# A change to a kernel

A Trainium2 kernel in Tile. Each change is traced through the code before it is run; then its result is given, and at the end why.

## The inputs

From the reference program:

~~~python
D_MODEL = 1024
BATCH = 1
SEQ = 512
DEPTH = 2
HEAD_DIM = 64
ROT_DIM = HEAD_DIM // 4
ROPE_THETA = 500000.0
DIFF_HEADS = 4
DIFF_VDIM = 2 * HEAD_DIM
DIFF_QK_WIDTH = DIFF_HEADS * 2 * HEAD_DIM
DIFF_V_WIDTH = DIFF_HEADS * DIFF_VDIM
DIL_HEADS = 8
DIL_WIDTH = DIL_HEADS * HEAD_DIM
DIL_PATTERNS = ((128, 1), (512, 4), (2048, 16))
RNN_WIDTH = D_MODEL
LRU_BLOCKS = 16
LRU_BLOCK = RNN_WIDTH // LRU_BLOCKS
LRU_C = 8.0
CONV_WIDTH = 4
N_BRANCHES = 3
Q_BLOCK = 128
MEM_TOKENS = 256
XATTN_HEADS = 4
XATTN_HEAD_DIM = D_MODEL // XATTN_HEADS
FFN_HIDDEN = -(-8 * D_MODEL // (3 * 256)) * 256
DEEPNORM_ALPHA = (2 * DEPTH) ** 0.25
DEEPNORM_BETA = (8 * DEPTH) ** -0.25
LN_EPS = 1e-5
IN_SPLITS = (DIFF_QK_WIDTH, DIFF_QK_WIDTH, DIFF_V_WIDTH, RNN_WIDTH, RNN_WIDTH,
             DIL_WIDTH, DIL_WIDTH, DIL_WIDTH, N_BRANCHES * D_MODEL)
IN_WIDTH = sum(IN_SPLITS)
kernel_name = "hybrid_diffattn_rglru_dilated_deepnorm"
_drawn_inputs = setup_inputs
def setup_inputs(seed: int = 0) -> dict:
    key = jax.random.key(seed)
    ks = iter(jax.random.split(key, 32))
    nrm = lambda shape, scale: jax.random.normal(next(ks), shape, jnp.float32) * scale
    L, D = DEPTH, D_MODEL
    u = jax.random.uniform(next(ks), (L, RNN_WIDTH), jnp.float32, minval=0.9, maxval=0.999)
    p = u ** (1.0 / LRU_C)
    lru_lambda = jnp.log(p) - jnp.log1p(-p)
    return {
        "x": nrm((BATCH, SEQ, D), 1.0),
        "mem": nrm((BATCH, MEM_TOKENS, D), 1.0),
        "w_in": nrm((L, D, IN_WIDTH), D ** -0.5),
        "lam_qk": nrm((L, 4, HEAD_DIM), 0.1),
        "diff_subln": 1.0 + nrm((L, DIFF_VDIM), 0.05),
        "conv_w": nrm((L, CONV_WIDTH, RNN_WIDTH), CONV_WIDTH ** -0.5),
        "conv_b": nrm((L, RNN_WIDTH), 0.01),
        "gate_w": nrm((L, 2, LRU_BLOCKS, LRU_BLOCK, LRU_BLOCK), LRU_BLOCK ** -0.5),
        "gate_b": nrm((L, 2, RNN_WIDTH), 0.01),
        "lru_lambda": lru_lambda,
        "w_br_a": nrm((L, DIFF_V_WIDTH, D), DIFF_V_WIDTH ** -0.5),
        "w_br_b": nrm((L, RNN_WIDTH, D), RNN_WIDTH ** -0.5),
        "w_br_c": nrm((L, DIL_WIDTH, D), DIL_WIDTH ** -0.5),
        "w_out": nrm((L, D, D), D ** -0.5 * DEEPNORM_BETA),
        "ln1_g": 1.0 + nrm((L, D), 0.02),
        "ln1_b": nrm((L, D), 0.02),
        "xq": nrm((L, D, D), D ** -0.5),
        "xkv": nrm((L, D, 2 * D), D ** -0.5),
        "xo": nrm((L, D, D), D ** -0.5 * DEEPNORM_BETA),
        "ln2_g": 1.0 + nrm((L, D), 0.02),
        "ln2_b": nrm((L, D), 0.02),
        "w_up": nrm((L, D, 2 * FFN_HIDDEN), D ** -0.5),
        "w_down": nrm((L, FFN_HIDDEN, D), FFN_HIDDEN ** -0.5 * DEEPNORM_BETA),
        "ln3_g": 1.0 + nrm((L, D), 0.02),
        "ln3_b": nrm((L, D), 0.02),
    }
def setup_inputs(seed=0):
    import zlib
    import numpy as np
    out = dict(_drawn_inputs(seed))
    spreads = {}
    factors = {'diff_subln': 5.267, 'conv_b': 6.954, 'gate_b': 64.0}
    for name, (base, spread) in spreads.items():
        noise = np.random.default_rng([zlib.crc32(name.encode()), seed]).standard_normal(out[name].shape)
        drawn = base * np.exp(spread * noise) if base else spread * noise
        out[name] = __import__('jax').numpy.asarray(drawn.astype(out[name].dtype))
    for name, factor in factors.items():
        out[name] = (out[name] * factor).astype(out[name].dtype)
    return out
~~~

## The kernel

This version passes the check below.

~~~python
import math
from contextlib import ExitStack
import numpy as np
import concourse.bass as bass
import concourse.tile as tile
from concourse import mybir
from concourse.masks import make_identity
from concourse._compat import with_exitstack
F32 = mybir.dt.float32
F32R = mybir.dt.float32r
AF = mybir.ActivationFunctionType
ALU = mybir.AluOpType
AX = mybir.AxisListType
P = 128
D = 1024
S = 512
L = 2
MEM = 256
HID = 2816
NT = S // P
KT = D // P
ALPHA = (2 * L) ** 0.25
LN_EPS = 1e-5
COEF = 0.5 / ALPHA
EPS_LN = LN_EPS / (ALPHA * ALPHA)
GROUPS = ((0, 12), (12, 10))
OFF_AQ, OFF_AK, OFF_AV, OFF_RX, OFF_RG, OFF_CQ, OFF_CK, OFF_CV, OFF_GL = (
    0, 512, 1024, 1536, 2560, 3584, 4096, 4608, 5120)
NEG = -1.0e30
NCOLS = 65
class Step:
    def __init__(self, kind, chunks, **kw):
        self.kind = kind
        self.chunks = chunks
        self.act = None
        self.post = None
        self.pre = None
        self.need = ()
        self.pairs = 3
        self.__dict__.update(kw)
def make_program():
    chunks, steps = [], []
    def ch(name, l, k0, nk, c0, nc_):
        chunks.append((name, l, k0, nk, c0, nc_))
        return len(chunks) - 1
    def tile_step(name, l, c0, act, post, n0=0, n1=S, **kw):
        c = ch(name, l, 0, KT, c0, P)
        st = Step("a", [c], act=act, post=post, nk=KT, ncol=P, off=0, n0=n0, n1=n1, **kw)
        steps.append(st)
        return st
    def group(name, l, k0, nk, c0, act, post, pairs, tokens=NT, needs=None, pre=None):
        cs = [ch(name, l, k0 + 2 * k, 2, c0, 512) for k in range(nk // 2)]
        for t in range(tokens):
            st = Step("b", cs, act=act, post=post + (t,), t=t, pairs=pairs)
            if needs:
                st.need = tuple(n.format(t=t) for n in needs)
            if pre and t == 0:
                st.pre = pre
            steps.append(st)
    for l in range(L):
        def a_heads(h0, h1):
            for h in range(h0, h1):
                tile_step("w_in", l, OFF_AQ + P * h, "x", ("rope", l, "A", h, 0), pairs=6)
                tile_step("w_in", l, OFF_AK + P * h, "x", ("rope", l, "A", h, 1), pairs=6)
        if l == 0:
            a_heads(0, 2)
            group("w_in", l, 0, KT, OFF_AV, "x", ("v", l, "A"), 6)
            a_heads(2, 4)
        else:
            group("w_in", l, 0, KT, OFF_AV, "x", ("v", l, "A"), 6,
                  needs=("x%d_3_{t}" % (l - 1),))
            a_heads(0, 4)
        def c_pair(u):
            tile_step("w_in", l, OFF_CQ + P * u, "x", ("rope", l, "C", u, 0))
            tile_step("w_in", l, OFF_CK + P * u, "x", ("rope", l, "C", u, 1))
        def gates(br, *ns):
            for n in ns:
                tile_step("w_in", l, OFF_GL + {"A": 0, "B": D, "C": 2 * D}[br] + P * n, "x",
                          ("gate", l, br, n))
        def project(br, n):
            c = ch({"A": "w_br_a", "C": "w_br_c"}[br], l, 0, 4, P * n, 2 * P)
            for m in (0, 1):
                steps.append(Step("a", [c], act="o" + br, post=("merge", l, br, n + m), nk=4,
                                  ncol=2 * P, off=P * m, n0=0, n1=S, need=("o%s%d" % (br, l),)))
        group("w_in", l, 0, KT, OFF_CV, "x", ("v", l, "C"), 6)
        gates("A", *range(KT))
        c_pair(0)
        gates("C", 0)
        c_pair(1)
        project("A", 0)
        project("A", 2)
        c_pair(2)
        project("A", 4)
        project("A", 6)
        c_pair(3)
        for n in range(KT):
            st = tile_step("w_in", l, OFF_RX + P * n, "x", ("rx", l, n))
            if n == 0:
                st.pre = ("gw", l)
            tile_step("w_in", l, OFF_RG + P * n, "x", ("rg", l, n))
            if n < KT - 1:
                gates("C", n + 1)
            if n in (3, 4, 5, 7):
                project("C", {3: 0, 4: 2, 5: 4, 7: 6}[n])
        for n in range(KT):
            tile_step("w_in", l, OFF_GL + D + P * n, "x", ("gate", l, "B", n))
        for n in range(KT):
            tile_step("w_br_b", l, P * n, "oB", ("merge", l, "B", n), need=("oB%d" % l,),
                      pre=("mem", l) if n == 5 else None)
        for kt in range(2):
            tile_step("xkv", l, P * kt, "mem", ("memk", l, kt), n0=0, n1=MEM, pairs=5)
        for h in range(2):
            group("w_out", l, 0, KT, 512 * h, "m", ("ln", l, 1, h), 5,
                  needs=("m%d" % l,))
        for kt in range(2, KT):
            tile_step("xkv", l, P * kt, "mem", ("memk", l, kt), n0=0, n1=MEM, pairs=5)
        group("xkv", l, 0, KT, D, "mem", ("memv", l, 0), 6, tokens=2)
        for kt in range(KT):
            tile_step("xq", l, P * kt, "x", ("xq", l, kt), pairs=4,
                      need=tuple("x%d_1_%d" % (l, t) for t in range(NT)))
        group("xkv", l, 0, KT, D + 512, "mem", ("memv", l, 1), 5, tokens=2)
        for h in range(2):
            group("xo", l, 0, KT, 512 * h, "ox", ("ln", l, 2, h), 6,
                  needs=("ox%d_{t}" % l,))
        for gi, (j0, nj) in enumerate(GROUPS):
            if gi == 0:
                cs = [ch("w_up", l, 0, KT, HID * (i % 2) + P * (i // 2), P) for i in range(4)]
                for hf in range(2):
                    for i in range(4):
                        steps.append(Step(
                            "a", [cs[i]], act="x", nk=KT, ncol=P, off=0,
                            n0=256 * hf, n1=256 * hf + 256, bank="up%d" % i,
                            post=("up", l, i // 2, i % 2) if hf else None, pairs=6,
                            need=("x%d_2_%d" % (l, 2 * hf), "x%d_2_%d" % (l, 2 * hf + 1))))
            for j in range(j0 + (2 if gi == 0 else 0), j0 + nj):
                tile_step("w_up", l, P * j, "x", ("up", l, j, 0), pairs=6)
                tile_step("w_up", l, HID + P * j, "x", ("up", l, j, 1), pairs=6)
            for h in range(2):
                group("w_down", l, j0, nj, 512 * h, "h",
                      ("ln", l, 3, h) if gi else ("acc", l, h), 7)
    return chunks, steps
@with_exitstack
def kernel_body(
    ctx: ExitStack,
    tc: tile.TileContext,
    x_in: bass.AP,
    xT_in: bass.AP,
    memT_in: bass.AP,
    wts: bass.AP,
    cols_in: bass.AP,
    gw_in: bass.AP,
    lam_in: bass.AP,
    lnp_in: bass.AP,
    tabs_in: bass.AP,
    out: bass.AP,
):
    nc = tc.nc
    chunks, steps = make_program()
    NCH = len(chunks)
    cp = ctx.enter_context(tc.tile_pool(name="cp", bufs=1))
    big = ctx.enter_context(tc.tile_pool(name="big", bufs=1))
    psp = ctx.enter_context(tc.tile_pool(name="psp", bufs=1, space=bass.MemoryType.PSUM))
    ctx.enter_context(tc.manual_schedule())
    count = [0]
    def nm(s):
        count[0] += 1
        return "%s_%d" % (s, count[0])
    def a4(s, shape, dt=F32):
        return big.tile([P] + shape, dt, tag="a4", name=nm(s), bufs=37)
    def t2(s, width=S):
        return big.tile([P, width], F32, tag="t2", name=nm(s), bufs=16)
    def t2r(s):
        return big.tile([P, S], F32R, tag="t2", name=nm(s), bufs=16)
    def small(s):
        return big.tile([P, 16], F32, tag="sm", name=nm(s), bufs=24)
    def bank(s="ps"):
        return psp.tile([P, 512], F32, tag="bank", name=nm(s), bufs=8)
    def f(ap):
        return ap.bitcast(F32)
    V, A, G, T = nc.vector, nc.scalar, nc.gpsimd, nc.tensor
    def const(s, shape):
        return cp.tile([P] + shape, F32, tag=s, name=s)
    x_res = [const("x%d" % t, [D]) for t in range(NT)]
    tabs = const("tabs", [4, S])
    ropeC, ropeS, maskA, maskC = (tabs[:, i, :] for i in range(4))
    ident = const("ident", [P])
    cols = const("cols", [L, NCOLS])
    hb = const("hb", [L, 16])
    sp4 = const("sp4", [L, KT])
    nsp4 = const("nsp4", [L, KT])
    gain = const("gain", [L])
    neglam = const("neglam", [L])
    expo = const("expo", [1])
    def conv_w(l, k, n):
        return cols[:, l, k * 8 + n:k * 8 + n + 1]
    def conv_b(l, n):
        return cols[:, l, 32 + n:33 + n]
    last_use = [0] * NCH
    first_use = [None] * NCH
    for s, st in enumerate(steps):
        for c in st.chunks:
            last_use[c] = s
            if first_use[c] is None:
                first_use[c] = s
    raws, hi, lo = {}, {}, {}
    ptr = {"raw": 0, "split": 0}
    RAW_AHEAD = 3
    def load_raw():
        c = ptr["raw"]
        if c >= NCH:
            return
        raws[c] = a4("raw", [1024])
        nc.sync.dma_start(raws[c], wts[c])
        ptr["raw"] += 1
    def split_chunk(s):
        c = ptr["split"]
        while ptr["raw"] <= c:
            load_raw()
        h, lw, raw = a4("whi", [1024], F32R), a4("wlo", [1024], F32R), raws.pop(c)
        A.copy(h, raw)
        V.tensor_tensor(lw, raw, f(h), ALU.subtract)
        hi[c], lo[c] = h, lw
        ptr["split"] += 1
    def refill(s, pairs, limit):
        n = 0
        while ptr["split"] < NCH and n < limit:
            done = sum(1 for c in hi if last_use[c] <= s)
            if len(hi) - done >= pairs:
                break
            split_chunk(min(s, len(steps) - 1))
            n += 1
        for c in [c for c in hi if last_use[c] <= s]:
            del hi[c], lo[c]
        while ptr["raw"] < min(NCH, ptr["split"] + RAW_AHEAD):
            load_raw()
    acts = {}
    done = {}
    active, queue, fresh, arriving = [], [], [], []
    def mark(k):
        done[k] = done.get(k, 0) + 1
    goals = {}
    for l in range(L):
        goals["oA%d" % l] = goals["oC%d" % l] = 16
        goals["oB%d" % l] = KT
        goals["m%d" % l] = KT
        for t in range(NT):
            goals["ox%d_%d" % (l, t)] = 4
    def met(k):
        return done.get(k, 0) >= goals.get(k, 1)
    def step_side(g):
        try:
            next(g)
            return True
        except StopIteration:
            return False
    def advance():
        for g in list(active):
            if not step_side(g):
                active.remove(g)
        for _ in range(2 if queue and queue[0][0] == "x" else 1):
            if queue:
                g = queue.pop(0)[1]
                if step_side(g):
                    active.append(g)
        active.extend(fresh)
        fresh.clear()
        queue.extend(arriving)
        arriving.clear()
    def new_act(name, n):
        acts[name] = [(a4(name + "h", [2, S], F32R), a4(name + "l", [2, S], F32R))
                      for _ in range((n + 1) // 2)]
        return acts[name]
    def act_of(name, kt):
        h, lw = acts[name][kt // 2]
        return h[:, kt % 2, :], lw[:, kt % 2, :]
    def scores(sc, qk, c, i, w):
        qh, ql, kk = qk
        r = slice(64 * c, 64 * c + 64)
        T.matmul(sc[:, :w], qh[:, c, i * P:(i + 1) * P], kk[:, c, :w], start=True, stop=False)
        T.matmul(sc[:, :w], ql[r, i * P:(i + 1) * P], kk[r, c, :w], start=False, stop=True)
    def attn_a(l, h, i, qk):
        w = (i + 1) * P
        st = small("st")
        pr = [t2("pr"), t2("pr")]
        for c in range(2):
            sc = bank("sc")
            scores(sc, qk, c, i, w)
            V.tensor_tensor_reduce(pr[c][:, :w], sc[:, :w], maskA[:, (3 - i) * P:], -0.125, -NEG,
                                   ALU.add, ALU.min, st[:, c:c + 1])
        for c in range(2):
            A.activation(pr[c][:, :w], pr[c][:, :w], AF.Exp, scale=-1.0, bias=st[:, c:c + 1],
                         accum_out=st[:, 2 + c:3 + c])
        yield
        V.reciprocal(st[:, 4:6], st[:, 2:4])
        V.tensor_scalar(st[:, 6:7], st[:, 5:6], neglam[:, l:l + 1], None, ALU.mult)
        V.tensor_scalar(pr[0][:, :w], pr[0][:, :w], st[:, 4:5], None, ALU.mult)
        V.scalar_tensor_tensor(pr[0][:, :w], pr[1][:, :w], st[:, 6:7], pr[0][:, :w],
                               ALU.mult, ALU.add)
        yield
        tp = bank("tp")
        for j in range(i + 1):
            T.transpose(tp[:, j * P:(j + 1) * P], pr[0][:, j * P:(j + 1) * P], ident)
        wT = t2("wT")
        A.copy(wT[:, :w], tp[:, :w])
        yield
        o = bank("o")
        for j in range(i + 1):
            T.matmul(o[:, :P], wT[:, j * P:(j + 1) * P], acts["vA"][j][:, h * P:(h + 1) * P],
                     start=(j == 0), stop=(j == i))
        on = t2("on")
        A.activation(on[:, P:2 * P], o[:, :P], AF.Square, scale=1.0 / math.sqrt(P),
                     accum_out=st[:, 7:8])
        V.tensor_scalar(st[:, 8:9], st[:, 7:8], LN_EPS, None, ALU.add)
        G.tensor_tensor(st[:, 9:10], st[:, 8:9], expo, ALU.pow)
        V.tensor_scalar(on[:, :P], o[:, :P], st[:, 9:10], None, ALU.mult)
        yield
        ot = bank("ot")
        T.transpose(ot[:, :P], on[:, :P], ident)
        dh, dl = (a[:, i * P:(i + 1) * P] for a in act_of("oA", h))
        A.activation(dh, ot[:, :P], AF.Copy, scale=gain[:, l:l + 1])
        V.scalar_tensor_tensor(dl, ot[:, :P], gain[:, l:l + 1], f(dh), ALU.mult, ALU.subtract)
        mark("oA%d" % l)
    def attn_c(l, u, i, qk):
        w = (i + 1) * P
        st = small("st")
        pr = [t2("pr"), t2("pr")]
        for c in range(2):
            sc = bank("sc")
            scores(sc, qk, c, i, w)
            V.tensor_tensor_reduce(pr[c][:, :w], sc[:, :w], maskC[:, (3 - i) * P:], -0.125, -NEG,
                                   ALU.add, ALU.min, st[:, c:c + 1])
        for c in range(2):
            A.activation(pr[c][:, :w], pr[c][:, :w], AF.Exp, scale=-1.0, bias=st[:, c:c + 1],
                         accum_out=st[:, 2 + c:3 + c])
        yield
        V.reciprocal(st[:, 4:6], st[:, 2:4])
        for c in range(2):
            V.tensor_scalar(pr[c][:, :w], pr[c][:, :w], st[:, 4 + c:5 + c], None, ALU.mult)
        yield
        wT = [t2("wT"), t2("wT")]
        for c in range(2):
            tp = bank("tp")
            for j in range(i + 1):
                T.transpose(tp[:, j * P:(j + 1) * P], pr[c][:, j * P:(j + 1) * P], ident)
            A.copy(wT[c][:, :w], tp[:, :w])
        yield
        o = bank("o")
        for c in range(2):
            for j in range(i + 1):
                T.matmul(o[64 * c:64 * c + 64, :P],
                         acts["vC"][j][:, (2 * u + c) * 64:(2 * u + c + 1) * 64],
                         wT[c][:, j * P:(j + 1) * P], start=(j == 0), stop=(j == i))
        dh, dl = (a[:, i * P:(i + 1) * P] for a in act_of("oC", u))
        A.copy(dh, o[:, :P])
        V.tensor_tensor(dl, o[:, :P], f(dh), ALU.subtract)
        mark("oC%d" % l)
    def attn_x(l, h, i, q):
        st = small("st")
        sc = bank("sc")
        for k in range(2):
            T.matmul(sc[:, :MEM], q[:, k, i * P:(i + 1) * P],
                     acts["mk"][h // 2][:, 2 * (h % 2) + k, :], start=(k == 0), stop=(k == 1))
        pr = t2("pr")
        V.tensor_reduce(st[:, 0:1], sc[:, :MEM], axis=AX.X, op=ALU.max)
        V.tensor_scalar(st[:, 1:2], st[:, 0:1], -0.0625, None, ALU.mult)
        A.activation(pr[:, :MEM], sc[:, :MEM], AF.Exp, scale=0.0625, bias=st[:, 1:2],
                     accum_out=st[:, 2:3])
        V.reciprocal(st[:, 3:4], st[:, 2:3])
        V.tensor_scalar(pr[:, :MEM], pr[:, :MEM], st[:, 3:4], None, ALU.mult)
        yield
        tp = bank("tp")
        for j in range(2):
            T.transpose(tp[:, j * P:(j + 1) * P], pr[:, j * P:(j + 1) * P], ident)
        wT = t2("wT")
        A.copy(wT[:, :MEM], tp[:, :MEM])
        yield
        o = bank("o")
        for k in range(2):
            for j in range(2):
                T.matmul(o[:, k * P:(k + 1) * P],
                         acts["mv"][j][:, h * 256 + k * P:h * 256 + (k + 1) * P],
                         wT[:, j * P:(j + 1) * P], start=(j == 0), stop=(j == 1))
        oh, ol = acts["ox"][h]
        ov = o[:, :2 * P].rearrange("p (a b) -> p a b", a=2)
        A.copy(oh[:, :, i * P:(i + 1) * P], ov)
        V.tensor_tensor(ol[:, :, i * P:(i + 1) * P], ov, f(oh[:, :, i * P:(i + 1) * P]),
                        ALU.subtract)
        mark("ox%d_%d" % (l, i))
    lnst, lnp = {}, {}
    def ln_item(l, which, t, waits):
        st, xt = lnst.pop(t), x_res[t]
        gb, bb = lnp["g"], lnp["b"]
        V.bn_aggr(st[:, 12:14], st[:, 0:12])
        V.tensor_scalar(st[:, 14:15], st[:, 13:14], EPS_LN, None, ALU.add)
        G.tensor_tensor(st[:, 15:16], st[:, 14:15], expo, ALU.pow)
        V.scalar_tensor_tensor(xt, xt, st[:, 12:13], gb, ALU.subtract, ALU.mult)
        V.scalar_tensor_tensor(xt, xt, st[:, 15:16], bb, ALU.mult, ALU.add)
        if l == L - 1 and which == 3:
            nc.sync.dma_start(out[t * P:(t + 1) * P, :], xt)
            return
        for _ in range(waits):
            yield
        if t == 0:
            new_act("x", KT)
        for q in range(2):
            tp = bank("tp")
            for k in range(4):
                T.transpose(tp[:, k * P:(k + 1) * P],
                            xt[:, (4 * q + k) * P:(4 * q + k + 1) * P], ident)
            for k in range(2):
                xh, xl = acts["x"][2 * q + k]
                src = tp[:, 2 * k * P:2 * (k + 1) * P].rearrange("p (a b) -> p a b", a=2)
                dh, dl = xh[:, :, t * P:(t + 1) * P], xl[:, :, t * P:(t + 1) * P]
                A.copy(dh, src)
                V.tensor_tensor(dl, src, f(dh), ALU.subtract)
        mark("x%d_%d_%d" % (l, which, t))
    bt = {}
    def b_item(l, n):
        xc = bt.pop(("xc", n))
        yield
        yield
        gwt = acts["gw"][n // 4]
        zr, zi = bank("zr"), bank("zi")
        T.matmul(zr, gwt[:, n % 4, 0, :], xc, start=True, stop=True)
        T.matmul(zi, gwt[:, n % 4, 1, :], xc, start=True, stop=True)
        tr, ti = t2("tr"), t2("ti")
        A.activation(tr, zr, AF.Tanh, scale=0.5, bias=hb[:, l, n:n + 1])
        A.activation(ti, zi, AF.Tanh, scale=0.5, bias=hb[:, l, 8 + n:9 + n])
        yield
        if n % 2 == 0:
            bt["m"] = a4("m", [2, S])
        mp = bt["m"]
        a, m = t2("a"), mp[:, n % 2, :]
        A.activation(a, tr, AF.Exp, scale=nsp4[:, l, n:n + 1], bias=nsp4[:, l, n:n + 1])
        A.activation(tr, tr, AF.Tanh, scale=sp4[:, l, n:n + 1], bias=sp4[:, l, n:n + 1])
        A.activation(m, a, AF.Square)
        V.scalar_tensor_tensor(ti, ti, 1.0, xc, ALU.add, ALU.mult)
        yield
        V.scalar_tensor_tensor(m, m, 1.0, tr, ALU.add, ALU.mult)
        bt[("s", n)] = (a, ti, m)
        if n % 2 == 0:
            return
        yield
        A.activation(mp, mp, AF.Sqrt, scale=0.25)
        yield
        for k in (n - 1, n):
            a, ti, m = bt[("s", k)]
            G.tensor_tensor(ti, ti, m, ALU.mult)
        yield
        for k in (n - 1, n):
            a, ti, m = bt.pop(("s", k))
            V.tensor_tensor_scan(m, a, ti, 0.0, ALU.mult, ALU.add)
            V.scalar_tensor_tensor(m, bt.pop(("ge", k)), 0.5, m, ALU.mult, ALU.mult)
            dh, dl = act_of("oB", k)
            A.copy(dh, m)
            V.tensor_tensor(dl, m, f(dh), ALU.subtract)
            mark("oB%d" % l)
    store = {}
    def rope_item(ps, l, br, h, which):
        raw, sh = t2("raw"), t2("sh")
        A.copy(raw, ps)
        V.stream_shuffle(sh, ps, [(j + 8) % 16 if j < 16 else j for j in range(32)])
        G.tensor_tensor(raw, raw, ropeC, ALU.mult)
        G.tensor_tensor(sh, sh, ropeS, ALU.mult)
        yield
        st = a4("qk" + br, [2, S], F32R)
        a, b = slice(0, 64), slice(64, P)
        V.tensor_tensor(raw, raw, sh, ALU.add)
        A.copy(st[a, 0, :], raw[a])
        A.copy(st[b, 1, :], raw[b])
        yield
        if which == 0:
            ql = t2r("ql")
            V.tensor_tensor(ql[a], raw[a], f(st[a, 0, :]), ALU.subtract)
            V.tensor_tensor(ql[b], raw[b], f(st[b, 1, :]), ALU.subtract)
            nc.sync.dma_start(f(st[b, 0, :]), f(st[a, 0, :]))
            nc.sync.dma_start(f(st[a, 1, :]), f(st[b, 1, :]))
            store[br, h] = (st, ql)
            return
        V.tensor_tensor(st[b, 0, :], raw[a], f(st[a, 0, :]), ALU.subtract)
        V.tensor_tensor(st[a, 1, :], raw[b], f(st[b, 1, :]), ALU.subtract)
        qk = store.pop((br, h)) + (st,)
        if h == 0:
            new_act("o" + br, 4)
        make = attn_a if br == "A" else attn_c
        launch = [(br, make(l, h, i, qk)) for i in range(NT)]
        if done.get("v%s%d" % (br, l), 0) < NT:
            store.setdefault("wait" + br, []).extend(launch)
        else:
            arriving.extend(launch)
    def post_rope(ps, l, br, h, which):
        g = rope_item(ps, l, br, h, which)
        next(g)
        fresh.append(g)
    def post_v(ps, l, br, t):
        if t == 0:
            acts["v" + br] = []
        if t % 2 == 0:
            store["v"] = a4("v" + br, [2, S])
        d = store["v"][:, t % 2, :]
        acts["v" + br].append(d)
        A.copy(d, ps)
        mark("v%s%d" % (br, l))
        if t == NT - 1:
            arriving.extend(store.pop("wait" + br, []))
    def post_gate(ps, l, br, n):
        if n % 2 == 0:
            store["g", br, n // 2] = a4("g", [2, S])
        A.activation(store["g", br, n // 2][:, n % 2, :], ps, AF.Tanh, scale=0.5)
    def post_merge(ps, l, br, n):
        g = store["g", br, n // 2][:, n % 2, :]
        if br == "A":
            if n % 2 == 0:
                store[("acc", n // 2)] = a4("acc", [2, S])
            V.scalar_tensor_tensor(store[("acc", n // 2)][:, n % 2, :], g, 1.0, ps,
                                   ALU.add, ALU.mult)
            return
        acc = store[("acc", n // 2)][:, n % 2, :]
        V.scalar_tensor_tensor(g, g, 1.0, ps, ALU.add, ALU.mult)
        V.tensor_tensor(acc, acc, g, ALU.add)
        if br == "B":
            if n == 0:
                acts["m"] = []
            if n % 2 == 0:
                acts["m"].append((a4("mh", [2, S], F32R), a4("ml", [2, S], F32R)))
            dh, dl = act_of("m", n)
            A.copy(dh, acc)
            V.tensor_tensor(dl, acc, f(dh), ALU.subtract)
            mark("m%d" % l)
    def post_rx(ps, l, n):
        if n == 0:
            acts["oB"] = []
        if n % 2 == 0:
            acts["oB"].append((a4("bh", [2, S], F32R), a4("bl", [2, S], F32R)))
        xc = t2("xc")
        V.tensor_scalar(xc, ps, conv_w(l, 3, n), conv_b(l, n), ALU.mult, ALU.add)
        for k in range(2, -1, -1):
            V.scalar_tensor_tensor(xc[:, 3 - k:], ps[:, :S - 3 + k], conv_w(l, k, n), xc[:, 3 - k:],
                                   ALU.mult, ALU.add)
        bt[("xc", n)] = xc
        g = b_item(l, n)
        next(g)
        fresh.append(g)
    def post_rg(ps, l, n):
        q, ge = t2("gq"), t2("ge")
        A.activation(q, ps, AF.Square)
        V.tensor_scalar(q, q, 0.044715, 1.0, ALU.mult, ALU.add)
        V.tensor_tensor(q, q, ps, ALU.mult)
        A.activation(q, q, AF.Tanh, scale=math.sqrt(2.0 / math.pi))
        V.scalar_tensor_tensor(ge, q, 1.0, ps, ALU.add, ALU.mult)
        bt[("ge", n)] = ge
    def post_ln(ps, l, which, half, t):
        if half == 0:
            lnst[t] = small("ln")
            if t == 0:
                load_lnp(l, which)
        xs = x_res[t][:, half * 512:(half + 1) * 512]
        co = {1: COEF, 2: 1.0 / ALPHA, 3: COEF}[which]
        V.scalar_tensor_tensor(xs, ps, co, xs, ALU.mult, ALU.add)
        V.bn_stats(lnst[t][:, 6 * half:6 * half + 6], xs)
        if half == 1:
            waits = 3 if which == 1 or (which == 2 and t == NT - 1) else 1
            g = ln_item(l, which, t, waits)
            if step_side(g):
                fresh.append(g)
    def load_lnp(l, which):
        for i, k in enumerate("gb"):
            tl = a4("ln" + k, [1024])
            nc.sync.dma_start(tl, lnp_in[l, which - 1, i].partition_broadcast(P))
            lnp[k] = tl
    def post_acc(ps, l, half, t):
        xs = x_res[t][:, half * 512:(half + 1) * 512]
        V.scalar_tensor_tensor(xs, ps, COEF, xs, ALU.mult, ALU.add)
    def post_memk(ps, l, kt):
        if kt == 0:
            acts["mk"] = [a4("mk", [4, MEM]), a4("mk", [4, MEM])]
        A.copy(acts["mk"][kt // 4][:, kt % 4, :], ps[:, :MEM])
    def post_memv(ps, l, half, t):
        if half == 0 and t == 0:
            acts["mv"] = [a4("mv", [1024]), a4("mv", [1024])]
        A.copy(acts["mv"][t][:, 512 * half:512 * half + 512], ps)
        if half == 1 and t == 1:
            mark("vx%d" % l)
            arriving.extend(store.pop("waitX", []))
    def post_xq(ps, l, kt):
        h = kt // 2
        if kt == 0:
            new_act("ox", KT)
        if kt % 2 == 0:
            store["xq"] = a4("xq", [2, S])
        A.copy(store["xq"][:, kt % 2, :], ps)
        if kt % 2 == 1:
            items = [("x", attn_x(l, h, i, store["xq"])) for i in range(NT)]
            if h < 2 or "vx%d" % l in done:
                arriving.extend(items)
            else:
                store.setdefault("waitX", []).extend(items)
    def post_up(ps, l, j, which):
        if which == 0:
            g = t2("fg")
            A.activation(g, ps, AF.Tanh, scale=0.5)
            V.scalar_tensor_tensor(g, g, 1.0, ps, ALU.add, ALU.mult)
            store["fg", j] = g
            return
        g = store.pop(("fg", j))
        if j in (GROUPS[0][0], GROUPS[1][0]):
            acts["h"] = []
            store["j0"] = j
        if (j - store["j0"]) % 2 == 0:
            acts["h"].append((a4("hh", [2, S], F32R), a4("hl", [2, S], F32R)))
        dh, dl = act_of("h", j - store["j0"])
        V.tensor_tensor(g, g, ps, ALU.mult)
        A.copy(dh, g)
        V.tensor_tensor(dl, g, f(dh), ALU.subtract)
    POST = {"rope": post_rope, "v": post_v, "gate": post_gate, "merge": post_merge, "rx": post_rx,
            "rg": post_rg, "ln": post_ln, "acc": post_acc, "memk": post_memk, "memv": post_memv,
            "xq": post_xq, "up": post_up}
    def split_act(pairs, raws_):
        for (h, lw), r in zip(pairs, raws_):
            A.copy(h, r)
            V.tensor_tensor(lw, r, f(h), ALU.subtract)
    def pre_mem(l):
        rs = []
        acts["mem"] = []
        for q in range(2):
            r = a4("mraw", [4, MEM])
            nc.sync.dma_start(r, memT_in[:, 4 * q:4 * q + 4, :])
            h, lw = a4("mh", [4, MEM], F32R), a4("ml", [4, MEM], F32R)
            A.copy(h, r)
            V.tensor_tensor(lw, r, f(h), ALU.subtract)
            acts["mem"].append((h, lw))
    def pre_gw(l):
        acts["gw"] = []
        for q in range(2):
            g = a4("gw", [4, 2, P])
            nc.sync.dma_start(g, gw_in[l, :, 4 * q:4 * q + 4])
            acts["gw"].append(g)
    PRE = {"mem": pre_mem, "gw": pre_gw}
    banks = {}
    def emit_main(st):
        if st.kind == "a":
            key = getattr(st, "bank", None)
            if key is None:
                ps = bank("ps")
            else:
                if key not in banks:
                    banks[key] = bank("ps")
                ps = banks[key]
                if st.post:
                    del banks[key]
            c = st.chunks[0]
            for kt in range(st.nk):
                if st.act == "mem":
                    mh, ml = acts["mem"][kt // 4]
                    xh, xl = mh[:, kt % 4, :], ml[:, kt % 4, :]
                else:
                    xh, xl = act_of(st.act, kt)
                o = kt * st.ncol + st.off
                wh, wl = hi[c][:, o:o + P], lo[c][:, o:o + P]
                xh, xl = xh[:, st.n0:st.n1], xl[:, st.n0:st.n1]
                pv = ps[:, st.n0:st.n1]
                T.matmul(pv, wh, xh, start=(kt == 0), stop=False)
                T.matmul(pv, wh, xl, start=False, stop=False)
                T.matmul(pv, wl, xh, start=False, stop=(kt == st.nk - 1))
            return ps
        ps = bank("ps")
        n = 2 * len(st.chunks)
        for i in range(n):
            c = st.chunks[i // 2]
            if st.act == "mem":
                mh, ml = acts["mem"][i // 4]
                xh, xl = mh[:, i % 4, :], ml[:, i % 4, :]
            else:
                xh, xl = act_of(st.act, i)
            xh, xl = xh[:, st.t * P:(st.t + 1) * P], xl[:, st.t * P:(st.t + 1) * P]
            o = 512 * (i % 2)
            wh, wl = hi[c][:, o:o + 512], lo[c][:, o:o + 512]
            T.matmul(ps, xh, wh, start=(i == 0), stop=False)
            T.matmul(ps, xh, wl, start=False, stop=False)
            T.matmul(ps, xl, wh, start=False, stop=(i == n - 1))
        return ps
    load_raw()
    xr = []
    for q in range(4):
        r = a4("xr", [2, S])
        nc.sync.dma_start(r, xT_in[:, 2 * q:2 * q + 2, :])
        xr.append(r)
    load_raw()
    nc.sync.dma_start(tabs, tabs_in)
    new_act("x", KT)
    h0, l0, r0 = a4("whi", [1024], F32R), a4("wlo", [1024], F32R), raws.pop(0)
    A.copy(h0, r0)
    V.tensor_tensor(l0, r0, f(h0), ALU.subtract)
    hi[0], lo[0] = h0, l0
    ptr["split"] = 1
    split_act(acts["x"], xr)
    make_identity(nc, ident)
    V.memset(expo, -0.5)
    def setup_params():
        nc.sync.dma_start(cols, cols_in.rearrange("l p c -> p l c"))
        lq = t2("lq")
        nc.sync.dma_start(lq, lam_in.partition_broadcast(P))
        for t in range(NT):
            nc.sync.dma_start(x_res[t], x_in[t * P:(t + 1) * P, :])
        for l in range(L):
            A.activation(hb[:, l, :], cols[:, l, 40:56], AF.Copy, scale=0.5)
            li = 0.8 - 0.6 * math.exp(-0.3 * l)
            V.tensor_scalar(gain[:, l:l + 1], cols[:, l, 64:65], 1.0 - li, None, ALU.mult)
        s1 = small("s1")
        pr = t2("lp")
        for l in range(L):
            o = l * 256
            V.tensor_tensor(pr[:, o:o + 64], lq[:, o:o + 64], lq[:, o + 64:o + 128], ALU.mult)
            V.tensor_tensor(pr[:, o + 64:o + 128], lq[:, o + 128:o + 192], lq[:, o + 192:o + 256],
                            ALU.mult)
            V.tensor_reduce(s1[:, 2 * l:2 * l + 2],
                            pr[:, o:o + 128].rearrange("p (a b) -> p a b", a=2),
                            axis=AX.X, op=ALU.add)
        A.activation(s1[:, 4:8], s1[:, 0:4], AF.Exp)
        for l in range(L):
            li = 0.8 - 0.6 * math.exp(-0.3 * l)
            V.scalar_tensor_tensor(neglam[:, l:l + 1], s1[:, 5 + 2 * l:6 + 2 * l], -li,
                                   s1[:, 4 + 2 * l:5 + 2 * l], ALU.add, ALU.subtract)
    def setup_decay():
        s1, e, z, acc = small("s1"), small("e"), small("z"), small("acc")
        lam = cols[:, :, 56:64]
        zz, ee, aa = (t.rearrange("p (l n) -> p l n", l=2) for t in (z, e, acc))
        V.tensor_scalar(zz, lam, -1.0, None, ALU.mult)
        V.tensor_tensor(aa, zz, lam, ALU.max)
        A.activation(e, acc, AF.Exp, scale=-1.0)
        V.tensor_scalar(acc, e, 2.0, None, ALU.add)
        V.reciprocal(acc, acc)
        V.tensor_tensor(e, e, acc, ALU.mult)
        V.tensor_tensor(s1, e, e, ALU.mult)
        V.tensor_scalar(acc, s1, 1.0 / 21.0, None, ALU.mult)
        for k in range(9, 0, -1):
            V.scalar_tensor_tensor(acc, acc, 1.0 / (2 * k + 1), s1, ALU.add, ALU.mult)
        V.scalar_tensor_tensor(acc, acc, 1.0, e, ALU.add, ALU.mult)
        V.tensor_scalar(z, z, 0.0, 4.0, ALU.max, ALU.mult)
        fl = sp4.rearrange("p l n -> p (l n)")
        V.scalar_tensor_tensor(fl, acc, 8.0, z, ALU.mult, ALU.add)
        V.tensor_scalar(nsp4.rearrange("p l n -> p (l n)"), fl, -1.0, None, ALU.mult)
    prev = None
    refill(-1, 2, 1)
    for s, st in enumerate(steps):
        if s:
            refill(s - 1, steps[s - 1].pairs, 2)
        while ptr["split"] <= max(st.chunks):
            split_chunk(s)
        if prev is not None and prev[0].post:
            POST[prev[0].post[0]](prev[1], *prev[0].post[1:])
        if s == 1:
            setup_params()
        if s == 20:
            setup_decay()
        if st.pre:
            PRE[st.pre[0]](*st.pre[1:])
        advance()
        while not all(met(k) for k in st.need):
            print('forced', s, st.post, st.need)
            assert active or queue or fresh or arriving, (s, st.need)
            advance()
        prev = (st, emit_main(st))
    POST[prev[0].post[0]](prev[1], *prev[0].post[1:])
    while active or queue or fresh or arriving:
        advance()
_INS = ["x_in", "xT_in", "memT_in", "wts", "cols_in", "gw_in", "lam_in", "lnp_in", "tabs_in"]
def _tables():
    pos = np.arange(S, dtype=np.float32)
    half = 8
    inv = np.power(np.float32(500000.0), (-2.0 * np.arange(half, dtype=np.float32) / 16).astype(np.float32))
    ang = (pos[None, :] * inv[:, None].astype(np.float32)).astype(np.float32)
    cos, sin = np.cos(ang), np.sin(ang)
    tabs = np.zeros((P, 4, S), np.float32)
    tabs[:, 0, :] = 1.0
    for b in (0, 64):
        tabs[b:b + 8, 0], tabs[b + 8:b + 16, 0] = cos, cos
        tabs[b:b + 8, 1], tabs[b + 8:b + 16, 1] = -sin, sin
    d = 384 + np.arange(P)[:, None] - np.arange(S)[None, :]
    tabs[:, 2] = np.where(d >= 0, 0.0, NEG)
    c = ((d >= 0) & (d <= 128)).astype(int) + ((d >= 0) & (d % 4 == 0)) + ((d >= 0) & (d % 16 == 0))
    tabs[:, 3] = np.where(c > 0, 8.0 * np.log(np.maximum(c, 1)), NEG)
    return tabs
def _layout(inp):
    inp = {k: np.asarray(v) for k, v in inp.items()}
    chunks, _ = make_program()
    wts = np.empty((len(chunks), P, 1024), np.float32)
    for i, (name, l, k0, nk, c0, ncol) in enumerate(chunks):
        w = inp[name][l][k0 * P:(k0 + nk) * P, c0:c0 + ncol]
        wts[i] = w.reshape(nk, P, ncol).transpose(1, 0, 2).reshape(P, 1024)
    x = inp["x"].reshape(S, D)
    xT = x.T.reshape(KT, P, S).transpose(1, 0, 2)
    memT = inp["mem"].reshape(MEM, D).T.reshape(KT, P, MEM).transpose(1, 0, 2)
    cols = np.zeros((L, P, NCOLS), np.float32)
    gw = np.zeros((L, P, KT, 2, P), np.float32)
    lnp = np.empty((L, 3, 2, D), np.float32)
    for l in range(L):
        for k in range(4):
            cols[l, :, k * 8:(k + 1) * 8] = inp["conv_w"][l, k].reshape(8, P).T
        cols[l, :, 32:40] = inp["conv_b"][l].reshape(8, P).T
        for g in range(2):
            cols[l, :, 40 + 8 * g:48 + 8 * g] = inp["gate_b"][l, g].reshape(8, P).T
            for n in range(16):
                o = 64 * (n % 2)
                gw[l, o:o + 64, n // 2, g, o:o + 64] = inp["gate_w"][l, g, n]
        cols[l, :, 56:64] = inp["lru_lambda"][l].reshape(8, P).T
        cols[l, :, 64] = inp["diff_subln"][l]
        for i in range(3):
            lnp[l, i, 0] = inp["ln%d_g" % (i + 1)][l]
            lnp[l, i, 1] = inp["ln%d_b" % (i + 1)][l]
    return {"x_in": x, "xT_in": xT, "memT_in": memT, "wts": wts, "cols_in": cols, "gw_in": gw,
            "lam_in": inp["lam_qk"].reshape(-1), "lnp_in": lnp, "tabs_in": _tables()}
def kernel(**inputs):
    import concourse.bacc as _bacc
    from concourse.bass_utils import run_bass_kernel_spmd as _run
    laid = _layout(inputs)
    nc = _bacc.Bacc("TRN2", target_bir_lowering=False, num_devices=1)
    arrays, args = {}, []
    for name in _INS:
        a = np.ascontiguousarray(laid[name])
        arrays[f"in_{name}_dram"] = a
        args.append(nc.dram_tensor(f"in_{name}_dram", a.shape, F32, kind="ExternalInput").ap())
    args.append(nc.dram_tensor("out_0_dram", (S, D), F32, kind="ExternalOutput").ap())
    with tile.TileContext(nc) as tc:
        kernel_body(tc, *args)
    r = _run(nc, [arrays], core_ids=[0])
    return np.asarray(r.results[0]["out_0_dram"]).reshape(1, S, D)
~~~

## The check

Each version is built for the chip and then run in the instruction-level simulator with its race detector on. The run must end, and the outputs must be finite and agree with the reference within bounds. A version can fail by a data race, a semaphore race, a deadlock, NaN or inf, wrong values, a read of memory that it has not written, or a refusal by the build. The simulator fills memory that was never written with NaN and refuses most reads of bytes that still belong to an earlier tile. Tile gives a tile its slot at its first write; tiles of one tag take their slots in the order in which the code first writes them, while other ready work may be reordered; a deadlock over slots is found when the kernel is built. The race detector takes semaphore waits and drains, with what follows from them, as order. Queue order serves between TensorE's matmuls and transposes, except in the row-tile case below; on another engine it does not order a compute instruction's write after an earlier compute instruction's read, whatever the distance. It also counts as data races, when nothing orders them, two engines on one PSUM bank and 32-partition quadrant, reads included; two matmuls from different row tiles of one tiling mode into one bank and quadrant; and two Pool instructions in which different Q7 cores both read or both write the same 16 partitions, the cores being counted from each operand's start partition. A wait on an engine's compute instruction covers its earlier compute instructions. Most reads of SBUF or PSUM bytes last written under another tensor's name are refused, padding included.

## Change 1, to the kernel above

~~~diff
--- before.py
+++ after.py
@@ -202,7 +202,7 @@
             last_use[c] = s
             if first_use[c] is None:
                 first_use[c] = s
-    raws, hi, lo = {}, {}, {}
+    raws, hi, lo, late = {}, {}, {}, []
     ptr = {"raw": 0, "split": 0}
     RAW_AHEAD = 3
     def load_raw():
@@ -218,9 +218,15 @@
             load_raw()
         h, lw, raw = a4("whi", [1024], F32R), a4("wlo", [1024], F32R), raws.pop(c)
         A.copy(h, raw)
-        V.tensor_tensor(lw, raw, f(h), ALU.subtract)
         hi[c], lo[c] = h, lw
+        late.append((lw, raw, h, G if chunks[c][0] == "xkv" and chunks[c][4] < D else V))
         ptr["split"] += 1
+    def flush():
+        for lw, raw, h, eng in late:
+            eng.tensor_tensor(lw, raw, f(h), ALU.subtract)
+        late.clear()
+        while ptr["raw"] < min(NCH, ptr["split"] + RAW_AHEAD):
+            load_raw()
     def refill(s, pairs, limit):
         n = 0
         while ptr["split"] < NCH and n < limit:
@@ -231,8 +237,6 @@
             n += 1
         for c in [c for c in hi if last_use[c] <= s]:
             del hi[c], lo[c]
-        while ptr["raw"] < min(NCH, ptr["split"] + RAW_AHEAD):
-            load_raw()
     acts = {}
     done = {}
     active, queue, fresh, arriving = [], [], [], []
@@ -257,7 +261,7 @@
         for g in list(active):
             if not step_side(g):
                 active.remove(g)
-        for _ in range(2 if queue and queue[0][0] == "x" else 1):
+        for _ in range({"x": 2, "y": 4}.get(queue[0][0], 1) if queue else 0):
             if queue:
                 g = queue.pop(0)[1]
                 if step_side(g):
@@ -312,6 +316,7 @@
                      accum_out=st[:, 7:8])
         V.tensor_scalar(st[:, 8:9], st[:, 7:8], LN_EPS, None, ALU.add)
         G.tensor_tensor(st[:, 9:10], st[:, 8:9], expo, ALU.pow)
+        yield
         V.tensor_scalar(on[:, :P], o[:, :P], st[:, 9:10], None, ALU.mult)
         yield
         ot = bank("ot")
@@ -590,7 +595,7 @@
             store["xq"] = a4("xq", [2, S])
         A.copy(store["xq"][:, kt % 2, :], ps)
         if kt % 2 == 1:
-            items = [("x", attn_x(l, h, i, store["xq"])) for i in range(NT)]
+            items = [("x" if h < 3 else "y", attn_x(l, h, i, store["xq"])) for i in range(NT)]
             if h < 2 or "vx%d" % l in done:
                 arriving.extend(items)
             else:
@@ -742,11 +747,13 @@
         V.tensor_scalar(nsp4.rearrange("p l n -> p (l n)"), fl, -1.0, None, ALU.mult)
     prev = None
     refill(-1, 2, 1)
+    flush()
     for s, st in enumerate(steps):
         if s:
             refill(s - 1, steps[s - 1].pairs, 2)
         while ptr["split"] <= max(st.chunks):
             split_chunk(s)
+            flush()
         if prev is not None and prev[0].post:
             POST[prev[0].post[0]](prev[1], *prev[0].post[1:])
         if s == 1:
@@ -761,6 +768,7 @@
             assert active or queue or fresh or arriving, (s, st.need)
             advance()
         prev = (st, emit_main(st))
+        flush()
     POST[prev[0].post[0]](prev[1], *prev[0].post[1:])
     while active or queue or fresh or arriving:
         advance()
~~~

### Trace

1. The hunks in order.
 - `late` is added beside `hi`, `lo`.
 - `split_chunk` still copies `h` but no longer writes `lw`. It queues `(lw, raw, h, eng)`, with GpSimd for `xkv` chunks at column < D. Tag `a4`, `[128,1024]`.
 - `flush()` issues the queued subtracts and tops up raw loads.
 - `refill` loses its raw top-up.
 - `advance` starts up to 4 items when the queue head is `"y"`.
 - `attn_a` gains a `yield` between the `pow` and the scaling of `o`, so one PSUM bank is held longer.
 - `post_xq` tags head 3 as `"y"`.
 - `flush()` is called after the first refill, inside the `while ptr["split"] <= max(st.chunks)` loop, and after `emit_main`.

2. Moved write: who writes `lo[c]` before its first read? The reader is `emit_main`, with `lo[c][:, o:o + 512]` or `lo[c][:, o:o + P]`. A chunk split by `refill` in the same trip is not flushed before `emit_main` unless the `while` loop also runs. So each chunk must be split by a refill at least one step before its first use, or the `while` loop must run at that step. This has to be counted along the program.

3. First trips. Chunk 0 is split by hand with its own subtract. `refill(-1, 2, 1)` splits chunk 1 and the first `flush()` writes its `lw`.
 - s=1: `refill(0, 6, 2)`, one live, splits 2 and 3. The step reads chunk 1, already written. The closing flush writes 2 and 3.
 - s=2: live 2, 3, splits 4, 5; reads chunk 2.
 - s=3: live 3, 4, 5, splits 6, 7; reads chunk 3.
 - s=4, the first V group with chunks 4..7: refill splits 8, 9. Chunks 6, 7 were flushed at the end of s=3, so the group reads written tiles.

4. Next group. At s=5..7 the live set 4..9 is six, so refill stops. s=8 splits 10, 11; s=9 splits 12, 13; s=10 splits 14, 15. The `OFF_CV` group with chunks 12..15 starts at s=12, two steps after chunk 15 was split and flushed. Fine here as well.

5. The long stretch with `pairs = 3`. After each refill the live set is the current chunk and the next two. A `project` chunk stays live over its two steps, because `last_use` is the second of them. A newly split chunk is therefore first read two steps later, after a flush. The gate steps, `w_in` steps and `w_br_b` steps all use the default 3, so the margin stays at three up to the end of `w_br_b`.

6. Transition to `w_out`, layer 0. Call the last `w_br_b` chunk w7, the two `memk` chunks k0 and k1, the first `w_out` group Oa..Od, and the second group Oe onward. Chunk order equals step order, since `ch` is called as steps are made.
 - Before w7: live {w7, k0, k1}.
 - Before k0: `refill` with w7's pairs 3. w7 is done, two are live, and Oa is split. Flushed after k0's matmuls.
 - Before k1: k0's pairs are 5. Live {k1, Oa}; limit 2 allows Ob and Oc, giving four. Flushed after k1's matmuls.
 - Before the first `w_out` step: k1's pairs are 5. k1 is done, live {Oa, Ob, Oc}; `len(hi) - done` is 3, so Od is split; it is then 4, so Oe is split; the limit of 2 is reached.

7. Does anything flush Od before that step reads it? `ptr["split"]` is now Oe + 1, and `max(st.chunks)` is Od. The condition `while ptr["split"] <= max(st.chunks)` is false, so its `flush()` is skipped. `POST` for `memk`, the `advance()` calls and the `need` loop never call `flush`. `emit_main` then takes `hi[c][:, o:o + 512], lo[c][:, o:o + 512]` for i = 6 and 7, where c is Od, and issues `T.matmul(ps, xh, wl, start=False, stop=False)` with `wl` in a tile that no instruction has yet written. Its subtract comes only in the `flush()` after `emit_main`.

8. Could reordering rescue it? The read comes before the write in the code, so the write counts as following the read; a dependency tracked from that order cannot put it earlier. Tile also gives a slot at the first write, so at this read the `wlo` tile does not have one yet. Its bytes are either unwritten or those of an earlier tile. In the old code, `V.tensor_tensor(lw, raw, f(h), ALU.subtract)` stood in `split_chunk`, which closed exactly this case. The fault does not depend on timing.

9. Other hunks: GpSimd subtract. Its operands are `raw`, `h` and `lw`, all SBUF float32-sized; the Trainium skill bars GpSimd from PSUM, and none of them is there, so their memory placement is legal. Each operand starts at partition 0, so each Q7 core stays on its own 16 partitions.

10. Raw loads. `split_chunk` still has `while ptr["raw"] <= c: load_raw()`, so a raw tile is always written by its DMA before `A.copy(h, raw)`. Moving the top-up into `flush` only changes when the prefetch is issued. The queued `raw` reference keeps the same tile for the later subtract.

11. The extra `yield` in `attn_a`. `o` is allocated, then the same advance may allocate `tp` and two `sc` banks for younger items, the main step takes one, and in the next advance the oldest item takes `ot` before the scaling is issued. That is about five of eight banks, so no circular wait over the `bank` tag shows.

12. `advance`. With an empty queue the expression gives 0 trips; the old code's inner `if queue` did nothing then. For `"y"`, up to four `attn_x` items start in one advance, each taking one `sc` bank whose readers are issued at once. No cycle appears.

13. Weighing. One fault is found, and it is certain on every schedule: the first `w_out` step of layer 0 reads the low part of its fourth chunk before anything writes it. The slot, bank and engine changes show no earlier fault. The forecast is a refused read of an unwritten tile, whether it is caught as the kernel is built or when the simulator reaches that matmul. NaN spreading from the unwritten bytes would be the same fault seen later.

Verdict before the run: it reads memory that it has not written, or goes out of bounds (chance of passing: 4 in 100).

### Result

The version read memory that it had not written, or went out of bounds.

~~~text
RuntimeError: Attempt to read data for sbuf tensor wlo_867_4474 (id: 619) accessed memory that's potentially conflicting with
  - whi_831_4277 (line 169, id: 588)
~~~

## Trying a fix

Steps 6 and 7 already found this fault. `wlo_867_4474` (id 619) is likely the unwritten low tile of Od, and its bytes were last those of `whi_831_4277` (id 588). A repair must issue the queued subtracts before `emit_main` whenever the step's own chunk is still queued.

~~~diff
--- before.py
+++ after.py
@@ -768,4 +768,6 @@
             assert active or queue or fresh or arriving, (s, st.need)
             advance()
+        if ptr["split"] - len(late) <= max(st.chunks):
+            flush()
         prev = (st, emit_main(st))
         flush()
~~~

`late` holds the newest splits, so `ptr["split"] - len(late)` is the first chunk without a low part. The guard also covers the second `memv` group after `xq` and `w_down` after `w_up`, whose last chunk is likewise split in the trip that reads it. Tiles of tag `a4` live at an early flush do not exceed the old order's. The GpSimd subtract into float32r and the longer-held bank remain unproved. Chance of passing: 87 in 100.

The patched version passed the check.

The run confirms that the guard closes the fault and shows no second one; the patched version was not run on a chip. It cures: the subtract comes before its reader, while other steps keep the deferral. At guarded steps it gives up issuing the subtracts after the matmuls. The try's "`w_down` after `w_up`" is too wide: it holds for the six-chunk group, since the five-chunk group is fully split and flushed one step earlier. Its list is also incomplete: the guard fires too at the first step of the second `xo` group and of layer 1's `OFF_AV` group, where `refill` splits the last two chunks in the trip that reads them. No run tested the other hunks alone.

## Why change 1 failed

The deciding rule, no read of bytes that still belong to an earlier tile, comes from the check and the message. Before the change `split_chunk` issued the subtract at once, so a chunk split in the trip that read it already had its low part. The code's order would harm a chip too: the matmul would multiply by stale bytes (not run).

The trace in hindsight. Steps 6 and 7 decided it, and their counts hold. The try's "likely" can be settled from the code: counting the `nm` calls up to that split gives the low tile of Od the number 867, as in `wlo_867_4474`.

Step 5 is false in "After each refill the live set is the current chunk and the next two": at s=16 the refill still uses the 6 pairs of s=15, so chunks 16 to 19, four, are live. Its "first read two steps later" is also too narrow: chunk 19 waits three steps, and a chunk split before the first step of a `project` pair waits three, or four where another pair follows directly, as `project("A", 2)` follows `project("A", 0)`. Every margin in that stretch still exceeds one step, so the conclusion survives.

The message settles step 8's doubt: the bytes belonged to an earlier tile. Step 11's "about five of eight banks" was an estimate; the patched version, with the same `yield`, passed.

To carry over. When a write is moved out of the function that allocates a tile into a deferred flush, check each step at which a refill both splits a chunk and lets that same step read it. Test the flush condition against what is still pending, not against what has been split.
